# A change to a kernel

A Trainium2 kernel in raw Bass. Each change is traced through the code before it is run; then its result is given, and at the end why.

## The inputs

From the reference program:

~~~python
D_MODEL = 1024
BATCH = 1
SEQ = 128
DEPTH = 2
DEC_BATCH = 1
DEC_SEQ = 512
PAST_LEN = 128
GRID_W = 64
N_EVEN = (DEPTH + 1) // 2
N_ODD = DEPTH // 2
D_MIX = D_MODEL
D_A = D_MIX // 2
H_A = 4
DH_A = D_A // H_A
CHUNK = 128
D_RG = D_MIX // 2
H_RG = 8
BLK_RG = D_RG // H_RG
CONV_W = 4
RG_C = 8.0
HEAD_DIM = 64
N_HEADS = D_MIX // HEAD_DIM
N_KV = 4
GQA = N_HEADS // N_KV
WINDOW = 128
QBLK = 128
ROPE_BASE = 10000.0
D_FF = 4 * D_MODEL
N_MOD = 6
EPS = 1e-6
NEG_INF = -1e30
kernel_name = 'hybrid_dit_gmlp_rglru_swa_step'
~~~

The reference program's inputs, by name, type and shape:

~~~text
x_prompt: float32 [1, 128, 1024]
x_sample: float32 [1, 512, 1024]
c: float32 [1, 1024]
state_rglru: float32 [1, 1, 2, 512]
cache_k: float32 [1, 1, 128, 4, 64]
cache_v: float32 [1, 1, 128, 4, 64]
c_ctx: float32 [1024]
w_mod: float32 [2, 1024, 6144]
b_mod: float32 [2, 6144]
norm_mix_pre: float32 [2, 1024]
norm_mix_post: float32 [2, 1024]
norm_ffn_pre: float32 [2, 1024]
norm_ffn_post: float32 [2, 1024]
w_ffn_in: float32 [2, 1024, 4096]
w_ffn_out: float32 [2, 4096, 1024]
w_in_even: float32 [1, 1024, 2048]
w_out_even: float32 [1, 1024, 1024]
gmlp_norm: float32 [1, 512]
gmlp_ws: float32 [1, 4, 128, 128]
gmlp_bs: float32 [1, 4, 128]
rg_conv_w: float32 [1, 2, 4, 512]
rg_conv_b: float32 [1, 2, 512]
rg_wa: float32 [1, 2, 8, 64, 64]
rg_ba: float32 [1, 2, 512]
rg_wi: float32 [1, 2, 8, 64, 64]
rg_bi: float32 [1, 2, 512]
rg_lambda: float32 [1, 2, 512]
w_qkv: float32 [1, 1024, 1536]
w_out_odd: float32 [1, 1024, 1024]
attn_sink: float32 [1, 16]
~~~

## The kernel

This version passes the check below. Parts that the changes do not touch are left out, as marked.

~~~python
from contextlib import ExitStack
import numpy as np
import concourse.bass as bass
from concourse import mybir
P = 128
D = 1024
KD = D // P
TT = 5
TOK = TT * P
LAT = 4
FF = 4 * D
FC = FF // 512
HD = 64
NKV = 4
N_MOD = 6
RAWN = 2
RING = 6
AS = 6
EPS = 1e-6
AWAY = {(0, 4, 1, 0): "h_first", (0, 4, 1, 1): "h_second", (0, 5, 0, 1): "gates", (1, 5, 0, 1): "gates", (1, 4, 0, 0): "y_first", (1, 4, 0, 1): "gates", (1, 4, 1, 1): "y_second"}
G_MIX, G_FFN, CW, CB, BA, BI, LAM, ST, BS, NCOL = 0, 16, 32, 64, 72, 80, 88, 96, 104, 108
def schedule():
    loads, steps = [], []
    n = dict(block=0, a=0, b=0, m=0)
    def load(kind, **spec):
        blocks = 0 if kind == "mod" else 2
        if kind == "mod":
            spec["away"] = AWAY.get((spec["layer"], spec["c"], spec["half"], spec["kh"]))
        loads.append(dict(kind=kind, first=n["block"], blocks=blocks, m=n["m"], **spec))
        n["block"] += blocks
        return len(loads) - 1
    def step(kind, uses_a=0, uses_b=0, uses_m=0, frees=0, **spec):
        s = dict(kind=kind, a=n["a"], b=n["b"], m=n["m"], split=[], **spec)
        n["a"] += uses_a
        n["b"] += uses_b
        n["m"] += uses_m
        if frees:
            done = n.setdefault("freed", 0)
            s["split"] = list(range(done + RING, done + RING + frees))
            n["freed"] = done + frees
        s["frees"] = frees
        steps.append(s)
        return s
    pend = []
    def flush():
        if pend:
            kind, layer, c, half, k = pend.pop()
            step(kind, uses_m=1, layer=layer, c=c, half=half, n=k)
    cb, nread, nvec = [0], [0], [0]
    def mod(layer, c, half):
        flush()
        ld = load("mod", layer=layer, c=c, half=half, kh=0, n=nread[0], vec=None)
        load("mod", layer=layer, c=c, half=half, kh=1, n=nread[0], vec=None)
        step("mod", uses_m=1, layer=layer, c=c, half=half, ld=ld, n=cb[0])
        pend.append(("modfin", layer, c, half, cb[0]))
        cb[0] += 1
        nread[0] += 1
    def vec_load(layer, c, half):
        v = nvec[0]
        nvec[0] += 1
        ld = load("mod", layer=layer, c=c, half=half, kh=0, n=None, vec=v)
        load("mod", layer=layer, c=c, half=half, kh=1, n=None, vec=v)
        return dict(v=v, ld=ld, half=(layer, c, half))
    def vec_sum(vec):
        flush()
        step("vsum", uses_m=1, v=vec["v"], n=cb[0])
        pend.append(("vfin", *vec["half"], cb[0]))
        cb[0] += 1
    def apair(what, tile, src, col, part=None, ld=None, norm=0, kh=0):
        if ld is None:
            ld = load("acols", src=src, col=col)
        j = loads[ld]["first"]
        if part == 0:
            return step("A", uses_a=0, what=what, tile=tile, j=j, parts=(0,), fin=False, norm=norm, kh=kh), ld
        return step("A", uses_a=2, frees=2, what=what, tile=tile, j=j, parts=(1,) if part == 1 else (0, 1), fin=True, norm=norm, kh=kh), ld
    def bgroup(what, nb, t, j, ph=None):
        step("B", uses_b=1, frees=4 if t == TT - 1 else 0, what=what, nb=nb, t=t, j=j, ph=ph)
    def bhalf(src, nb, kh):
        return loads[load("bcols", src=src, col=512 * nb, kh=kh)]["first"]
    def bload(src, nb):
        j = bhalf(src, nb, 0)
        bhalf(src, nb, 1)
        return j
    tcount = [0]
    def P_(ph, t, parts=("post", "pre")):
        for part in parts:
            if (part == "post" and ph) or (part == "pre" and ph < 4):
                step(part, ph=ph, t=t, yb=n["b"] - 1)
                if part == "pre" and ph != 2 and (t < TT - 1 or not ph):
                    step("norm", ph=ph, t=t)
    def T_(ph, t, cut=True, groups=False):
        step("T", uses_m=0 if groups else 2, uses_b=2 if groups else 0, ph=ph, t=t, tm=n["m"], tb=n["b"] if groups else None, n=tcount[0])
        if cut:
            cut_()
    def cut_():
        of = next(s for s in reversed(steps) if s["kind"] == "T")
        step("cut", ph=of["ph"], t=of["t"], tm=of["tm"], tb=of["tb"], n=tcount[0])
        tcount[0] += 1
    def normed(ph, t):
        behind = 3 if ph == 2 else 2
        if t >= behind:
            T_(ph, t - behind, cut=False)
        P_(ph, t, ("post",))
        if t >= behind:
            cut_()
        P_(ph, t, ("pre",))
        if ph == 2 and t:
            step("norm", ph=ph, t=t - 1)
    def gate_out(layer, c, half):
        step("gout", q=gate_no(layer, c, half))
    def gate_in(layer, c, half):
        step("gin", q=gate_no(layer, c, half), layer=layer, c=c, half=half)
    def ffn(layer, fillers, ahead=None, vec=()):
        fill, vec = list(fillers), list(vec)
        ph = 1 if layer == 0 else 3
        def tiles(nt, part=None, ld=None):
            ld = apair("ffn", nt + 32 * layer, ("w1", layer), nt * P, part, ld, ph)[1]
            steps[-1]["by_rows"] = nt == 4 * FC - 2
            return ld
        ld = tiles(0, 0)
# ... lines 121 to 123 left out
        step("norm", ph=ph, t=TT - 1)
        cut_()
        later.update(a=n["a"], b=n["b"], m=n["m"])
        steps.append(later)
        T_(ph, TT - 1, groups=True)
        ahead_ld = load("acols", src=("w1", layer), col=2 * P)
        mod(*fill.pop(0))
        tiles(0, 1, ld)
        tiles(2, None, ahead_ld)
        for c in range(FC):
            if c + 1 < FC:
                tiles(4 * c + 4)
            l0 = load("w2", layer=layer, c=c, kh=0)
# ... lines 137 to 179 left out
    ld = load("acols", src=("w_in",), col=1536)
# ... lines 181 to 198 left out
    def rg(tile, d):
        step("rg", uses_a=2, tile=tile, d=d)
    def root(tile):
        step("root", tile=tile)
    fill = [(0, 2, 0), (0, 2, 1), (0, 3, 0), (0, 3, 1)]
    after = {("v", 0): [(rg, 0, 0)], ("v", 1): [(rg, 0, 1), (mod, *fill[0])], ("v", 2): [(root, 0)], ("v", 4): [(rg, 1, 0)],
             ("u", 0): [(rg, 1, 1), (step, "vroot"), (mod, *fill[1])], ("u", 1): [(root, 1)], ("u", 2): [(rg, 2, 0), (mod, *fill[2])],
             ("u", 3): [(rg, 2, 1)], ("u", 4): [(root, 2)]}
    for what, nb in (("v", 1), ("u", 0)):
# ... lines 208 to 216 left out
    ld = load("acols", src=("w_in",), col=1024)
# ... lines 218 to 240 left out
    for nb in (0, 1):
# ... lines 242 to 259 left out
    def unit(kind, i, **uses):
        step(kind, n=i, g=units[i][0], t=units[i][1], **uses)
    def turn(i, kts):
        step("TR", uses_m=1 if i < NKV else 0, n=i, g=units[i][0], t=units[i][1],
             kts=[kt for kt in kts if kt < len(key_tiles(units[i][1]))])
# ... lines 265 to 292 left out
    def keys_turned(t, group=None):
        k_read[t] = n["m"]
        step("kT", uses_m=1, t=t, group=group)
    for nb in (2, 0, 1):
# ... lines 297 to 333 left out
    for i in range(NKV, last + 1):
        around(i)
    def wout(nb, t, j, **spec):
        bgroup("wout", nb, t, j, ph=3)
        steps[-1].update(spec)
    j0 = bload(("w_out_odd",), 0)
    wout(0, 0, j0, pt=True)
# ... lines 341 to 343 left out
    wout(0, 1, j0, pt=True)
# ... lines 345 to 348 left out
    for nb in (0, 1):
# ... lines 350 to 355 left out
            if nb:
                normed(3, t)
    ffn(1, [(1, 5, 0), (1, 5, 1)])
    mod_step = {ld: i for i, s in enumerate(steps) if s["kind"] == "mod" for ld in (s["ld"], s["ld"] + 1)}
    mod_step.update({s["vec"][1] + s["vec"][2] // 2: i for i, s in enumerate(steps) if s.get("vec")})
    ring = [i for i, ld in enumerate(loads) if not ld.get("away")]
    owner = [i for i, ld in enumerate(loads) for _ in range(ld["blocks"])]
    pending = [(i, j) for i, s in enumerate(steps) for j in s["split"] if j < n["block"]]
    nused = 0
    for s in steps:
        s["split"], s["soon"] = [], {}
        if s["kind"] == "B" and s["frees"]:
            s["used"] = nused
            nused += 2
    groups = [i for i, s in enumerate(steps) if s["kind"] == "B"]
    behind = {i: k for i, k in zip(groups, groups[1:]) if steps[i]["what"] == steps[k]["what"]}
    at = 0
    last_qkv = [i for i, s in enumerate(steps) if s["kind"] == "B" and s["what"] == "qkv"][-1]
    last_turn = [i for i, s in enumerate(steps) if s["kind"] == "cut" and s["ph"] == 2][-2]
    last_g2 = [i for i, s in enumerate(steps) if s["kind"] == "G2" and s["layer"] == 0][-1]
    last_values = [i for i, s in enumerate(steps) if s["kind"] == "PV"][-1]
    first_gates = next(i for i, s in enumerate(steps) if s["kind"] == "A" and s["what"] == "gate")
    second_gates = [i for i, s in enumerate(steps) if s["kind"] == "A" and s["what"] == "gate"][1]
    fourth_out = [i for i, s in enumerate(steps) if s["kind"] == "B" and s["what"] == "wout"][3]
    last_inputs = [i for i, s in enumerate(steps) if s["kind"] == "rg"][-1]
    for i, j in pending:
        rank = [b for w, b in pending if w == i].index(j)
        place = last_inputs if i == first_gates else behind.get(i, i) if rank > 1 else i
        if i == last_qkv and rank > 1:
            place = last_values
        if i == last_g2 and rank > 1:
            place = last_turn
        if i == second_gates:
            place = fourth_out
        if steps[i]["kind"] == "B" and steps[i]["what"] == "wout" and steps[i]["nb"] and rank < 2:
            place = next(k for k in range(i, len(steps)) if steps[k]["kind"] == "cut" and steps[k]["t"] == TT - 1)
        at = max([at, place] + [mod_step[ld] for ld in ring[max(0, ring.index(owner[j]) - 9):max(0, ring.index(owner[j]) - (0 if loads[owner[j] - 1].get("away") else 1))] if ld in mod_step])
        steps[at]["split"].append((j, steps[i]))
# ... lines 394 to 396 left out
def gate_no(layer, c, half):
    return 4 * layer + 2 * (c == 5) + half
def key_tiles(t):
    if t == 0:
        return [0]
    return sorted([TT] + list(range(max(1, t - 1), min(LAT, t + 1) + 1)), key=key_slot)
def key_slot(k):
    return {0: 0, 1: 1, 2: 2, TT: 3, 3: 4, 4: 5}[k]
def mask_start(t):
    return {0: P, 1: 2 * P, 4: 4 * P}.get(t, 0)
def pv_steps(n):
    return sum(len(key_tiles(t)) for t in range(1, TT) for _ in range(NKV) if t * NKV + _ < n)
def hybrid_step(nc, A):
    f32, f32r, bf16 = mybir.dt.float32, mybir.dt.float32r, mybir.dt.bfloat16
    ALU, ACT, AX = mybir.AluOpType, mybir.ActivationFunctionType, mybir.AxisListType
    LOADS, STEPS = schedule()
    ctx = ExitStack()
    with ctx:
        def sb(name, shape, dt=f32):
            return ctx.enter_context(nc.sbuf_tensor(name, shape, dt))
        def alias(name, shape, dt=f32):
            with nc.sbuf_tensor(name, shape, dt) as t:
                return t
        def sem(name):
            return ctx.enter_context(nc.semaphore(name))
        X = sb("X", [P, TT, D])
        EARLY_H = alias("EARLY_H", [P, 2 * KD * TOK])
        HH = sb("HH", [P, KD, TOK], f32r)
        HL = sb("HL", [P, KD, TOK], f32r)
        WHF = alias("WHF", [P, RING * 1024])
        WH = sb("WH", [P, RING, 1024], f32r)
        WL = sb("WL", [P, RING, 1024], f32r)
        RAW = sb("RAW", [P, RAWN, 2048])
        MX = alias("MX", [P, 2 * AS * TOK])
        MXR = alias("MXR", [P, 2 * AS * TOK], f32r)
        AH = sb("AH", [P, AS, TOK], f32r)
        AL = sb("AL", [P, AS, TOK], f32r)
        ACCR = alias("ACCR", [P, TT, D], f32r)
        ACC = sb("ACC", [P, TT, D])
        GG = sb("GG", [P, 4, D])
        QS = alias("QS", [P, 2, 512], f32r)
        HF = sb("HF", [P, KD, P])
        PART = sb("PART", [P, 512])
        Q2B = sb("Q2B", [P, 512])
        GC = sb("GC", [P, 8, 2, 4])
        GCB = sb("GCB", [P, 2, 2, 2, 4])
        GCN = sb("GCN", [P, 2, 2, 2, 4])
        IDN = sb("IDN", [P, P])
        CC = sb("CC", [P, 2, KD])
        CSG = sb("CSG", [P, 2, KD])
        CL = sb("CL", [P, KD, 32])
        MODC = sb("MODC", [P, 2, 4, KD, 2])
        PC = sb("PC", [P, NCOL])
        BC = sb("BC", [P, 2, N_MOD * KD])
        STAT = sb("STAT", [P, TT, 6])
        YSQ = sb("YSQ", [P, TT, 2])
        EPSC = sb("EPSC", [P, 1])
        MARK = sb("MARK", [P, 1])
        LG = sb("LG", [P, 4, 8])
        NCL = sb("NCL", [P, 8])
        NS = sb("NS", [P, 8])
        SV = sb("SV", [P, TT, 3])
        AST = sb("AST", [P, 2, 6, 4])
        SINK = sb("SINK", [P, 16])
        NSINK = sb("NSINK", [P, 16])
        ONES = sb("ONES", [P, 32])
        PS = ctx.enter_context(nc.psum_tensor("PS", [P, 8, 512], f32))
        PSF = PS[:, :, :].rearrange("p b n -> p (b n)")
        U = ACC[:, :, 0:512]
        V = ACC[:, :, 512:1024]
        XR = MX[:, 0:2560].rearrange("p (j n) -> p j n", j=4)
        GT = MX[:, 2560:5120].rearrange("p (j n) -> p j n", j=4)
        BD = MX[:, 5120:7168].rearrange("p (w d j n) -> p w d j n", w=2, d=2, j=4)
        GMN = MX[:, 7168:7680]
        YBH, YBL = (MXR[:, c:c + 2560].rearrange("p (j n) -> p j n", j=4) for c in (0, 2560))
        YAH, YAL = ACCR[:, :, 512:1024], MXR[:, 5120:7680].rearrange("p (t n) -> p t n", t=TT)
        VSUM = [GG[:, 1 - i, :].rearrange("p (v n) -> p v n", v=2) for i in (0, 1)]
        GGF = GG[:, :, :].rearrange("p v n -> p (v n)")
        RG = [GGF[:, i * TOK:(i + 1) * TOK] for i in range(6)]
        RR, II, TH = RG[0:2], RG[2:4], RG[4:6]
        WST, WSR = HF[:, 0:4, :], HF[:, 4:8, :]
        SHEET, SHEET2 = HF[0:NCOL, 0, :], HF[0:2 * N_MOD * KD, 1, :]
        KH = AH[:, :, :].rearrange("p s n -> p (s n)")[:, 0:3072].rearrange("p (g n) -> p g n", g=NKV)
        KL = AL[:, :, :].rearrange("p s n -> p (s n)")[:, 0:3072].rearrange("p (g n) -> p g n", g=NKV)
        QK2 = GGF[:, 0:512]
        ROPE = GGF[:, 512:1024].rearrange("p (w t n) -> p w t n", w=2, t=LAT)
        KTOK = GGF[:, 1024:2048].rearrange("p (s n) -> p s n", s=4)
        Q2 = [PART[:, :], Q2B[:, :]]
        Z = GGF.rearrange("p (u h n) -> p u h n", u=2, h=4)
        XCB = sb("XCB", [P, 2 * TOK])
        XC = [XCB[:, i * TOK:(i + 1) * TOK] for i in range(2)]
        YG = XCB[:, 0:D]
        MASK = XCB[:, 0:896]
        PT_LOAD = next(i for i, ld in enumerate(LOADS) if ld.get("src") == ("w_out_odd",)) + 1
        LAST = TT * NKV - 1
        def weights_t(i, kt):
            if i < NKV:
                return ACC[:, 0, 512 * (i % 2):512 * (i % 2) + 512]
            if i == LAST and kt:
                return HF[:, 4 * (kt - 1):4 * kt, :].rearrange("p h n -> p (h n)")
            if i == LAST:
                return RAW[:, RAW_NO[PT_LOAD] % RAWN, 512 * 3:512 * 4]
            return RAW[:, RAW_NO[PT_LOAD] % RAWN, 512 * kt:512 * kt + 512]
        def vv(t):
            c = AS * TOK * (t // 3) + 3072 + 256 * (t % 3)
            return MX[:, c:c + 256]
        def k_tok(t):
            return KTOK[:, {0: 0, TT: 1}.get(t, 2 + t % 2), :]
        HALF_H = KD * TOK // 2
        EARLY = {2: MX[:, 0:2048], 3: MX[:, 2048:4096], 4: GGF[:, 0:2048],
                 5: EARLY_H[:, HALF_H:HALF_H + 2048], 6: EARLY_H[:, 3 * HALF_H:3 * HALF_H + 2048],
                 7: GGF[:, 2048:4096]}
        PLACES = dict(h_first=EARLY_H[:, 0:2048], h_second=EARLY_H[:, HALF_H:HALF_H + 2048], gates=GGF[:, 2048:4096],
                      y_first=ACC[:, 1:3, :].rearrange("p t n -> p (t n)"), y_second=ACC[:, 3:5, :].rearrange("p t n -> p (t n)"))
        EARLY.update({i: PLACES[ld["away"]] for i, ld in enumerate(LOADS) if ld.get("away")})
        RAW_NO = {ld: r for r, ld in enumerate(i for i in range(len(LOADS)) if i not in EARLY)}
        RAW_LD = sorted(RAW_NO)
        early_in = {i: sem(f"early_in{i}") for i in EARLY}
        raw_in = [sem(f"raw_in{i}") for i in range(RAWN)]
# ... lines 516 to 523 left out
        b_ready = [sem(f"b_ready{i}") for i in range(2)]
# ... lines 525 to 530 left out
        dve_done, act_done = sem("dve_done"), sem("act_done")
# ... lines 532 to 535 left out
        ysum, xsum, x_new, xn_ready, yg_ready = sem("ysum"), sem("xsum"), sem("x_new"), sem("xn_ready"), sem("yg_ready")
# ... lines 537 to 547 left out
        l1_in = [sem(f"l1_in{i}") for i in range(4)]
# ... lines 549 to 551 left out
        qk_ready, v_done = sem("qk_ready"), sem("v_done")
# ... lines 553 to 565 left out
        def upto(eng, pair, n):
            eng.wait_ge(pair[n % 2], n // 2 + 1)
        def input_ready(eng, n):
            for half in (0, 1):
                eng.wait_ge(h_lo[half], n)
        HEAD, TAIL = slice(0, 256), slice(256, TOK)
        LAST_TURNS = {s["t"]: s["m"] + 1 for s in STEPS if s["kind"] == "T" and s["ph"] == 2}
        LAST_GATES = [s["a"] + 1 for s in STEPS if s["kind"] == "A" and s["what"] == "gate"][-1]
        FIRST_OUT = next(s["b"] for s in STEPS if s["kind"] == "B" and s["what"] == "wout")
        EARLY_OUT = [s["b"] for s in STEPS if s.get("pt")]
        CHUNK_B = [s["b"] + 1 for s in STEPS if s["kind"] == "G2" and s["t"] == TT - 1]
        PV_M = [s["m"] for s in STEPS if s["kind"] == "PV"]
        KT_M = [s["m"] for s in STEPS if s["kind"] == "kT"][-1]
        SHEET_M = [s["m"] for s in STEPS if s["kind"] == "sheet"][0]
        PART_M = [s["m"] for s in STEPS if s["kind"] in ("modfin", "vfin")]
        MOD_M = [s["m"] for s in STEPS if s["kind"] in ("mod", "vsum")]
        VSUM_M = [s["m"] for s in STEPS if s["kind"] == "vsum"]
        YA_M = [s["m"] for s in STEPS if s["kind"] == "ya"]
        Q_M = [s["m"] for s in STEPS if s["kind"] == "Q"]
        TR_M = [s["m"] for s in STEPS if s["kind"] == "TR" and s["n"] < NKV]
        GATE_PART = [s["m"] for s in STEPS if s["kind"] == "modfin" and (s["layer"], s["c"]) == (1, 2)][-1]
        QKV_B = [s["b"] for s in STEPS if s["kind"] == "B" and s["what"] == "qkv"][-1]
        def xt_banks(t):
            return [PS[:, 2 * (t % 3) + q, :] for q in (0, 1)]
        def first_h(f):
            return ACC[:, :, P * f:P * f + P]
        def junk(ph):
            return XCB[:, 0:D] if ph == 0 or ph % 2 else GG[:, 0, :]
        OUT_LATE = LOADS[PT_LOAD + 1]["first"] % RING
        assert OUT_LATE + 2 <= RING
        ZX = WHF[:, 1024 * OUT_LATE:1024 * OUT_LATE + 2048].rearrange("p (h n) -> p h n", h=4)
        def weights_of(i):
            if i < NKV:
                return GGF[:, 2048 + 512 * i:2560 + 512 * i].rearrange("p (h n) -> p h n", h=4)
            return (Z[:, 0, :, :], ZX, Z[:, 1, :, :])[(i - NKV) % 3]
        def gate_of(tile):
            return (GT[:, 3, :], XR[:, 3, :], XC[0], XC[1])[tile]
        def step_done(eng, s):
            if s["kind"] == "A":
                upto(eng, a_ready, s["a"] + 1)
            elif s["kind"] == "B":
                upto(eng, b_ready, s["b"])
            elif s["kind"] == "G2":
                upto(eng, b_ready, s["b"] + 1)
# ... lines 610 to 626 left out
        def pt_bank(i, kt):
            if i >= LAST - 1:
                return PS[:, (3 * (i - LAST + 1) + kt) % 4, :]
            return PS[:, 4 + (pv_steps(i) + kt) % 2, :]
        def pt_copies(eng, copy, i, who, kts):
            for q, (unit, kt, by, _) in enumerate(PT_TILES):
                if unit == i and by == who and kt in kts:
                    upto(eng, pt_mm, q)
                    if i < LAST:
                        upto(eng, m_ready, PV_M[i - 1])
                    else:
                        eng.wait_ge(s_done, 4 * (LAST + 1))
                        upto(eng, m_ready, PV_M[LAST - NKV])
                    copy(weights_t(i, kt), pt_bank(i, kt)).then_inc(pt_ready[who], 1)
        def w_view(ld, b):
            place = raw(ld)
            k = LOADS[ld]["kind"]
            if k == "acols":
                return place.rearrange("p (k n) -> p k n", k=KD)[:, :, P * b:P * b + P]
            return place[:, 1024 * b:1024 * b + 1024]
        def ring_view(buf, ld, j):
            k = LOADS[ld]["kind"]
            if k == "acols":
                return buf[:, j % RING, :].rearrange("p (k n) -> p k n", k=KD)
            return buf[:, j % RING, :]
        BLOCK_LOAD = {}
        for i, ld in enumerate(LOADS):
            for b in range(ld["blocks"]):
                BLOCK_LOAD[ld["first"] + b] = (i, b)
        def raw_arrived(eng, ld):
            if ld in EARLY:
                eng.wait_ge(early_in[ld], 16)
            else:
                eng.wait_ge(raw_in[RAW_NO[ld] % RAWN], 16 * (RAW_NO[ld] // RAWN + 1))
# ... lines 661 to 678 left out
        def raw(i):
            return EARLY[i] if i in EARLY else RAW[:, RAW_NO[i] % RAWN, :]
        def raw_dst(i, ld):
            k = {"mod": 4, "w2": 2, "acols": KD, "bcols": 4}[ld["kind"]]
            return raw(i).rearrange("p (k n) -> p k n", k=k)
        def a_bank(a):
            base = 1024 * (a % 2) + 256
            return PSF[:, base:base + TOK]
        def m_bank(u):
            return PS[:, 6 + u % 2, :]
        def turned(s, q):
            if s["tb"] is None:
                return m_bank(s["tm"] + q), s["tm"] + q, m_ready, m_free
            return PS[:, 4 + (s["tb"] + q) % 2, :], s["tb"] + q, b_ready, b_free
        def in_bank(s):
            return s["t"] < 3 and s["ph"] % 2
        def first_rows_of(s):
            if in_bank(s):
                return m_bank(s["tm"]).rearrange("p (k n) -> p k n", k=4)
            return HF[:, 0:4, :]
        def modc(layer, c):
            return MODC[:, layer, {0: 0, 1: 1, 3: 2, 4: 3}[c], :, :]
        GATES = [nc.dram_tensor(f"gates{q}", (2, 512), f32).ap() for q in range(8)]
        block = ctx.enter_context(nc.Block())
        @block.sync
        def _(sp):
            for t in range(TT):
                rows = A["x_prompt"][0] if t == 0 else A["x_sample"][0, (t - 1) * P:t * P, :]
                sp.dma_start(X[:, t, :], rows).then_inc(x_in[t], 16)
            for i, ld in enumerate(LOADS):
                if i in EARLY:
                    place = ld.get("away")
                    if place in ("h_first", "h_second"):
                        upto(sp, a_ready, LAST_GATES)
                    elif place in ("y_first", "y_second"):
                        upto(sp, m_ready, LAST_TURNS[2 if place == "y_first" else 4])
                    elif place == "gates" and ld["c"] == 4:
                        sp.wait_ge(x_new, 2 * TT)
                    elif place == "gates" and ld["layer"] == 0:
                        upto(sp, b_ready, FIRST_OUT)
                    elif place == "gates":
                        upto(sp, pt_mm, pv_steps(LAST) - 1)
                    sp.dma_start(raw_dst(i, ld), dram_view(ld)).then_inc(early_in[i], 16)
                    continue
                if RAW_NO[i] >= RAWN:
                    old = LOADS[RAW_LD[RAW_NO[i] - RAWN]]
                    if old["kind"] == "mod" and old["vec"] is not None:
                        sp.wait_ge(vec_read, 4 * old["vec"] + 2 * old["kh"] + 2)
                    elif old["kind"] == "mod" and old["kh"] == 0:
                        sp.wait_ge(mod_read, old["n"] + 1)
                    elif old["kind"] == "mod":
                        upto(sp, m_ready, old["m"])
                    else:
                        sp.wait_ge(w_lo, old["first"] + 2)
                    if i == PT_LOAD + RAWN:
                        upto(sp, m_ready, PV_M[-1])
                sp.dma_start(raw_dst(i, ld), dram_view(ld)).then_inc(raw_in[RAW_NO[i] % RAWN], 16)
            for t in range(TT):
                sp.wait_ge(x_new, 3 * TT + t + 1)
                dst = A["y_prompt"][0] if t == 0 else A["y_sample"][0, (t - 1) * P:t * P, :]
                sp.dma_start(dst, X[:, t, :]).then_inc(stored, 16)
            sp.wait_ge(stored, 16 * (2 + TT))
            sp.wait_ge(k_out, 16)
        @block.scalar
        def _(act):
            own = [0]
            def link(ins):
                own[0] += 1
                ins.then_inc(act_done, 1)
                act.wait_ge(act_done, own[0])
# ... lines 749 to 757 left out
            act.dma_start(SINK[:, :], A["attn_sink"].broadcast_to([P, 16])).then_inc(const_in[9], 16)
            def split(s, soon=False):
                for j, freed_by in s["split"]:
                    if (j in s["soon"]) != soon:
                        continue
                    ld, b = BLOCK_LOAD[j]
                    raw_arrived(act, ld)
                    if soon:
                        act.wait_ge(w_used, s["soon"][j])
                    else:
                        step_done(act, freed_by)
                    nc.scalar.copy(ring_view(WH, ld, j), w_view(ld, b)).then_inc(w_hi, 1)
            for s in STEPS:
                k = s["kind"]
# ... lines 772 to 775 left out
                elif k == "gin":
# ... lines 777 to 781 left out
                    elif kind:
                        act.wait_ge(x_new, TT)
                    else:
                        act.wait_ge(h_sum, 4)
# ... lines 786 to 819 left out
                elif k == "pre":
                    ph, t = s["ph"], s["t"]
                    if ph:
                        act.wait_ge(x_new, (ph - 1) * TT + t + 1)
                    else:
                        act.wait_ge(x_in[t], 16)
                        act.wait_ge(consts_made, 4)
                    link(nc.scalar.activation(junk(ph), X[:, t, :], ACT.Square, accum_out=STAT[:, t, 3:4]))
                    nc.scalar.activation(STAT[:, t, 4:5], STAT[:, t, 3:4], ACT.Sqrt, scale=1.0 / D, bias=EPSC[:, :])\
                        .then_inc(xsum, 1)
                elif k == "xt":
                    act.wait_ge(xt_mm, s["t"] + 1)
                    nc.scalar.copy(ACC[:, s["t"], 512:1024], xt_banks(s["t"])[1]).then_inc(xt_hi, 1)
                elif k == "h0":
                    f = s["f"]
                    act.wait_ge(h0_mod, f + 1)
                    nc.scalar.copy(HH[:, f, :].rearrange("p (t n) -> p t n", t=TT), first_h(f)).then_inc(h0_hi, 1)
                elif k == "cut":
                    ph, t, n_ = s["ph"], s["t"], s["n"]
# ... lines 839 to 841 left out
                    if n_:
                        act.wait_ge(h_lo[1], n_)
                    act.wait_ge(mod_done, 2 * ph + 2)
                    upto(act, ready, u)
# ... lines 846 to 853 left out
                    else:
                        upto(act, free, u - 1)
                    nc.scalar.copy(HH[:, 0:4, cols], first_rows_of(s)).then_inc(h_hi, 1)
                    upto(act, free, u)
                    nc.scalar.copy(HH[:, 4:8, cols], HF[:, 4:8, :]).then_inc(h_hi, 1)
                elif k == "A" and s.get("by_rows"):
                    for i in (0, 1):
                        a, tile, n_ = s["a"] + i, s["tile"] + i, 2 * (s["tile"] // 32) + i
                        act.wait_ge(rows_mm, n_ + 1)
                        if i:
                            act.wait_ge(rows_sq, n_)
                        else:
                            act.wait_ge(sq_ready, tile)
                        nc.scalar.activation(XC[0][:, HEAD], a_bank(a)[:, HEAD], ACT.Relu).then_inc(rows_relu, 1)
                        slot, c = tile % AS, (tile - AS) // 4
                        act.wait_ge(rows_sq, n_ + 1)
                        upto(act, b_ready, CHUNK_B[c])
                        nc.scalar.copy(AH[:, slot, HEAD], XC[1][:, HEAD]).then_inc(rows_hi, 1)
                    for i in (0, 1):
                        a, tile = s["a"] + i, s["tile"] + i
# ... lines 874 to 876 left out
                        act.wait_ge(sq_ready, tile + 1)
                        nc.scalar.copy(AH[:, tile % AS, TAIL], XC[1][:, TAIL]).then_inc(a_hi, 1)
                elif k == "A" and s["fin"]:
                    if s["what"] == "xr" and s["tile"] == 2:
                        upto(act, m_ready, SHEET_M)
                        act.dma_start(WSR, A["gmlp_ws"][0].rearrange("h p q -> p h q")).then_inc(wst_in, 16)
                    for i in (0, 1):
                        a, tile = s["a"] + i, s["tile"] + i
                        act.wait_ge(a_ready[a % 2], a // 2 + 1)
                        if s["what"] == "xr":
                            nc.scalar.copy(XR[:, tile, :], a_bank(a)).then_inc(a_free[a % 2], 1)
                        elif s["what"] == "gate":
                            if tile == 1:
# ... lines 890 to 894 left out
                        else:
# ... lines 896 to 900 left out
                            if tile >= AS:
                                upto(act, b_ready, CHUNK_B[c])
                            nc.scalar.copy(AH[:, slot, :], XC[1]).then_inc(a_hi, 1)
                elif k == "ybh":
                    for tile in (s["tile"], s["tile"] + 1):
                        act.wait_ge(yb_made, tile + 1)
                        nc.scalar.copy(YBH[:, tile, :], GT[:, tile, :]).then_inc(yb_hi, 1)
                elif k == "rg":
                    j, d = s["tile"], s["d"]
# ... lines 910 to 929 left out
                elif k == "B":
# ... lines 931 to 933 left out
                    if s["what"] == "v":
                        act.wait_ge(b_ready[b % 2], b // 2 + 1)
                        nc.scalar.activation(V[:, s["t"], :], bank, ACT.Gelu_apprx_tanh).then_inc(b_free[b % 2], 1)
                        act.wait_ge(b_free[b % 2], b // 2 + 1)
                        link(nc.scalar.activation(U[:, s["t"], :], V[:, s["t"], :], ACT.Square, accum_out=SV[:, s["t"], 0:1]))
                    elif s["what"] == "wout":
                        t, nb = s["t"], s["nb"]
                        act.wait_ge(b_ready[b % 2], b // 2 + 1)
                        dst = STAT[:, t, 0:1] if nb else YSQ[:, t, 0:1]
                        scratch = PART[:, :] if s["ph"] == 3 and nb == 0 else junk(1)[:, 0:512]
                        nc.scalar.activation(scratch, bank, ACT.Square, accum_out=dst).then_inc(y_squared, 1)
                        act.wait_ge(y_squared, TT * (s["ph"] - 1) + TT * nb + t + 1)
                        if nb == 0:
                            link(nc.scalar.activation(YSQ[:, t, 1:2], YSQ[:, t, 0:1], ACT.Identity, scale=1.0 / D, bias=EPSC[:, :]))
                    elif s["what"] == "u":
                        act.wait_ge(b_ready[b % 2], b // 2 + 1)
                        nc.scalar.activation(U[:, s["t"], :], bank, ACT.Gelu_apprx_tanh).then_inc(b_free[b % 2], 1)
                    elif s["what"] == "qkv" and s["nb"] == 2:
                        act.wait_ge(b_ready[b % 2], b // 2 + 1)
                        nc.scalar.copy(vv(s["t"]), PS[:, 4 + b % 2, 256:512]).then_inc(v_done, 1)
                elif k == "l1in":
                    upto(act, b_ready, CHUNK_B[FC - 1])
                    act.wait_ge(x_new, 2 * TT)
                    for first, src, n_ in ((0, 4, 1), (1, 0, 3), (4, 3, 3)):
                        act.dma_start(MASK[:, P * first:P * (first + n_)], A["mask"][:, P * src:P * (src + n_)]).then_inc(l1_in[0], 16)
                    act.dma_start(ROPE, A["rope"].rearrange("p (w t n) -> p w t n", w=2, t=LAT)).then_inc(l1_in[1], 16)
                    act.dma_start(k_tok(TT), A["cache_k"][0, 0].rearrange("p g d -> p (g d)")).then_inc(l1_in[2], 16)
                    act.dma_start(vv(TT), A["cache_v"][0, 0].rearrange("p g d -> p (g d)")).then_inc(l1_in[3], 16)
                elif k == "vroot":
                    act.wait_ge(act_done, own[0])
                    nc.scalar.activation(SV[:, :, 1:2], SV[:, :, 0:1], ACT.Sqrt, scale=1.0 / 512, bias=EPSC[:, :]).then_inc(vs_ready, 1)
                elif k == "kT":
                    u, c = s["m"], P * key_slot(s["t"])
                    act.wait_ge(m_ready[u % 2], u // 2 + 1)
                    nc.scalar.copy(KH[:, :, c:c + P], m_bank(u).rearrange("p (g n) -> p g n", g=NKV)).then_inc(k_hi, 1)
                elif k == "kvout":
                    upto(act, b_free, s["group"])
                    act.dma_start(A["new_k"].rearrange("p g d -> p (g d)"), k_tok(0)).then_inc(k_out, 16)
                    act.wait_ge(v_done, 1)
                    act.dma_start(A["new_v"].rearrange("p g d -> p (g d)"), vv(0)).then_inc(stored, 16)
                elif k == "exps":
                    i, z = s["n"], s["n"] % 2
# ... lines 976 to 983 left out
                elif k == "TR" and s["n"] < NKV:
# ... lines 985 to 987 left out
                    if i > 1:
                        upto(act, m_ready, PV_M[i - 2])
                    nc.scalar.copy(weights_t(i, 0), m_bank(u)).then_inc(m_free[u % 2], 1)
                elif k == "TR":
                    if s["n"] == NKV:
                        act.wait_ge(w_lo, LOADS[PT_LOAD]["first"] + 2)
                    pt_copies(act, nc.scalar.copy, s["n"], 1, s["kts"])
                elif k == "PV":
# ... lines 996 to 1002 left out
        def _(pool):
            def query_split(i):
                g, t = i % NKV, i // NKV
                if i > 1:
                    upto(pool, m_ready, Q_M[i - 2])
                q = ACC[:, t, 256 * g:256 * g + 256].rearrange("p (h d) -> p h d", h=4)
                hi, lo = (Q2[i % 2].rearrange("p (h w d) -> p h w d", h=4, w=2)[:, :, w, :] for w in (0, 1))
                nc.gpsimd.tensor_copy(hi.bitcast(f32r), q).then_inc(q_hi, 1)
                pool.wait_ge(q_hi, i + 1)
                nc.gpsimd.tensor_tensor(lo, q, hi, ALU.subtract).then_inc(q_split, 1)
            for s in STEPS:
# ... lines 1014 to 1027 left out
                if k == "Q" and s["n"] < LAST:
                    g, t = (s["n"] + 1) % NKV, (s["n"] + 1) // NKV
                    if t:
                        pool.wait_ge(qk_ready, LAT * (1 + g // 2) + t)
                    query_split(s["n"] + 1)
                if k == "exps" and 3 in s["heads"]:
# ... lines 1034 to 1057 left out
        def _(dve):
            own = [0]
            V_ = nc.vector
            def link(ins):
                own[0] += 1
                ins.then_inc(dve_done, 1)
                dve.wait_ge(dve_done, own[0])
# ... lines 1065 to 1071 left out
            def scans(d, j):
                seg = lambda lo, hi: slice(lo, hi) if d == 0 else slice(hi - 1, lo - 1 if lo else None, -1)
                link(V_.tensor_tensor_scan(TH[d][:, seg(0, P)], RR[d][:, seg(0, P)], II[d][:, seg(0, P)], 0.0, ALU.mult, ALU.add))
                link(V_.tensor_tensor_scan(TH[d][:, seg(P, TOK)], RR[d][:, seg(P, TOK)], II[d][:, seg(P, TOK)],
                                           PC[:, ST + 4 * d + j:ST + 4 * d + j + 1], ALU.mult, ALU.add))
                end = P - 1 if d == 0 else 0
                V_.tensor_copy(NS[:, 4 * d + j:4 * d + j + 1], TH[d][:, end:end + 1]).then_inc(h_ready, 1)
            def remainder(i):
                u, g, t = PV_M[i], i % NKV, i // NKV
                dve.wait_ge(mix_hi, i + 1)
                cols = slice(t * P, t * P + P)
                V_.tensor_tensor(HL[:, 2 * g:2 * g + 2, cols], m_bank(u)[:, 0:256].rearrange("p (k n) -> p k n", k=2),
                                 HH[:, 2 * g:2 * g + 2, cols].bitcast(f32), ALU.subtract).then_inc(m_free[u % 2], 1)
# ... lines 1085 to 1101 left out
            def y_in_acc(s):
                if s["ph"] % 2:
                    upto(dve, b_free, s["yb"])
                    upto(dve, b_free, s["yb"] - TT)
                else:
                    upto(dve, b_free, s["yb"] - 1)
                    upto(dve, b_free, s["yb"])
# ... lines 1109 to 1240 left out
                    if s["what"] == "xr" and s["fin"] and s["tile"] == 2:
# ... lines 1242 to 1280 left out
                        upto(dve, a_free, s["of"] + tile - pair[0])
# ... lines 1282 to 1464 left out
        def _(pe):
            MM = nc.tensor.matmul
            TR = nc.tensor.transpose
            def split3(out, w, x, first, last):
                (wh, wl), (xh, xl) = w, x
                MM(out, wh, xh, start=first, stop=False)
                MM(out, wh, xl, start=False, stop=False)
                return MM(out, wl, xh, start=False, stop=last)
            def a_acquire(a):
                if a >= 2:
                    pe.wait_ge(a_free[a % 2], a // 2)
            def b_acquire(b):
                if b >= 2:
                    pe.wait_ge(b_free[b % 2], b // 2)
            def m_acquire(u):
                if u >= 2:
                    pe.wait_ge(m_free[u % 2], u // 2)
            RANGE = ((0, 256), (256, TOK))
            def first_rows(i, j, kts):
                wh = WH[:, j % RING, :].rearrange("p (k n) -> p k n", k=KD)
                wl = WL[:, j % RING, :].rearrange("p (k n) -> p k n", k=KD)
                for kt in kts:
                    pe.wait_ge(h0_lo, kt + 1)
                    for c0, c1 in RANGE:
                        ins = split3(a_bank(i)[:, c0:c1], (wh[:, kt, :], wl[:, kt, :]), (HH[:, kt, c0:c1], HL[:, kt, c0:c1]),
                                     kt == 0, kt == KD - 1)
                return ins
# ... lines 1492 to 1749 left out
                    def transposed(kt):
                        q = base + kt
                        if i == LAST - 1 or (i == LAST and kt == 0):
                            pe.wait_ge(z_ready, 4 * (LAST + 1))
                        elif i == LAST or q >= 2:
                            _, _, by, count = PT_TILES[q - (4 if i == LAST else 2)]
                            pe.wait_ge(pt_ready[by], count)
                        for h in range(4):
                            ins = TR(pt_bank(i, kt)[:, P * h:P * h + P], weights_of(i)[:, h, P * kt:P * kt + P], IDN[:, :])
                        ins.then_inc(pt_mm[q % 2], 1)
                    def values(kt, u):
                        if i < NKV:
                            upto(pe, m_free, TR_M[i])
                        else:
                            _, _, by, count = PT_TILES[base + kt]
                            pe.wait_ge(pt_ready[by], count)
                        pt = weights_t(i, kt).rearrange("p (a s n) -> p s a n", a=2, s=2)
                        for par in (0, 1):
                            ins = MM(PS[64 * par:64 * par + 64, 6 + u % 2, 0:256], vv(keys[kt])[:, HD * g:HD * g + HD],
                                     pt[:, par, :, :], start=(kt == 0), stop=(kt == len(keys) - 1))
                        return ins
# ... lines 1771 to 1789 left out
_W = ["x_prompt", "x_sample", "c", "cache_k", "cache_v", "c_ctx", "w_mod", "b_mod", "norm_mix_post", "norm_ffn_post",
# ... lines 1791 to 1800 left out
    mask = np.concatenate([zero, zero, nxt, zero, prev, zero, nxt], 1).astype(np.float32)
# ... lines 1802 to 1804 left out
    row, col = (pos // grid).astype(np.float32)[:, None] * inv, (pos % grid).astype(np.float32)[:, None] * inv
    cos = np.concatenate([np.cos(row), np.cos(row), np.cos(col), np.cos(col)], 1)
    sin = np.concatenate([-np.sin(row), np.sin(row), -np.sin(col), np.sin(col)], 1)
    rope = np.stack([cos, sin]).reshape(2, LAT, P, HD).transpose(2, 0, 1, 3).reshape(P, -1).astype(np.float32)
    return dict(ident=np.eye(P, dtype=np.float32), sel=sel, mask=mask, rope=np.ascontiguousarray(rope))
def kernel(**inputs):
# ... lines 1811 to 1820 left out
    A = {n: nc.dram_tensor(f"in_{n}", a.shape, mybir.dt.from_np(a.dtype), kind="ExternalInput").ap() for n, a in arrays.items()}
    for n, shape in outs.items():
        A[n] = nc.dram_tensor(f"out_{n}", shape, mybir.dt.float32, kind="ExternalOutput").ap()
# ... lines 1824 to 1829 left out
~~~

## The check

Each version is built for the chip and then run in the instruction-level simulator with its race detector on. The run must end, and the outputs must be finite and agree with the reference within bounds. A version can fail by a data race, a semaphore race, a deadlock, NaN or inf, wrong values, a read of memory that it has not written, or a refusal by the build. The simulator fills memory that was never written with NaN and refuses most reads of bytes that still belong to an earlier tile.

## Change 1, to the kernel above

~~~diff
--- before.py
+++ after.py
@@ -17,7 +17,7 @@
 RING = 6
 AS = 6
 EPS = 1e-6
-AWAY = {(0, 4, 1, 0): "h_first", (0, 4, 1, 1): "h_second", (0, 5, 0, 1): "gates", (1, 5, 0, 1): "gates", (1, 4, 0, 0): "y_first", (1, 4, 0, 1): "gates", (1, 4, 1, 1): "y_second"}
+AWAY = {(0, 4, 1, 0): "h_first", (0, 4, 1, 1): "h_second", (0, 5, 0, 1): "gates", (1, 5, 0, 1): "gates", (0, 5, 1, 0): "a_first", (0, 5, 1, 1): "a_second", (1, 5, 1, 0): "a_first", (1, 5, 1, 1): "a_second", (1, 4, 0, 0): "y_first", (1, 4, 0, 1): "gates", (1, 4, 1, 1): "y_second"}
 G_MIX, G_FFN, CW, CB, BA, BI, LAM, ST, BS, NCOL = 0, 16, 32, 64, 72, 80, 88, 96, 104, 108
 def schedule():
     loads, steps = [], []
@@ -55,6 +55,17 @@
         pend.append(("modfin", layer, c, half, cb[0]))
         cb[0] += 1
         nread[0] += 1
+    def mod_pair(one, two):
+        flush()
+        for layer, c, half in (one, two):
+            ld = load("mod", layer=layer, c=c, half=half, kh=0, n=nread[0], vec=None)
+            load("mod", layer=layer, c=c, half=half, kh=1, n=nread[0], vec=None)
+            step("mod", uses_m=1, layer=layer, c=c, half=half, ld=ld, n=cb[0])
+            pend.append(("modfin", layer, c, half, cb[0]))
+            cb[0] += 1
+            nread[0] += 1
+        kind, layer, c, half, k = pend.pop(0)
+        step(kind, uses_m=1, layer=layer, c=c, half=half, n=k)
     def vec_load(layer, c, half):
         v = nvec[0]
         nvec[0] += 1
@@ -98,10 +109,11 @@
         tcount[0] += 1
     def normed(ph, t):
         behind = 3 if ph == 2 else 2
+        early = ph == 2 and t == TT - 1
         if t >= behind:
-            T_(ph, t - behind, cut=False)
+            T_(ph, t - behind, cut=early)
         P_(ph, t, ("post",))
-        if t >= behind:
+        if t >= behind and not early:
             cut_()
         P_(ph, t, ("pre",))
         if ph == 2 and t:
@@ -127,7 +139,7 @@
         steps.append(later)
         T_(ph, TT - 1, groups=True)
         ahead_ld = load("acols", src=("w1", layer), col=2 * P)
-        mod(*fill.pop(0))
+        mod_pair(fill.pop(0), fill.pop(0))
         tiles(0, 1, ld)
         tiles(2, None, ahead_ld)
         for c in range(FC):
@@ -359,6 +371,7 @@
     mod_step = {ld: i for i, s in enumerate(steps) if s["kind"] == "mod" for ld in (s["ld"], s["ld"] + 1)}
     mod_step.update({s["vec"][1] + s["vec"][2] // 2: i for i, s in enumerate(steps) if s.get("vec")})
     ring = [i for i, ld in enumerate(loads) if not ld.get("away")]
+    third_pairs = [i for i, ld in enumerate(loads) if ld.get("src", ("",))[0] == "w1" and ld["col"] == 4 * P]
     owner = [i for i, ld in enumerate(loads) for _ in range(ld["blocks"])]
     pending = [(i, j) for i, s in enumerate(steps) for j in s["split"] if j < n["block"]]
     nused = 0
@@ -371,6 +384,7 @@
     behind = {i: k for i, k in zip(groups, groups[1:]) if steps[i]["what"] == steps[k]["what"]}
     at = 0
     last_qkv = [i for i, s in enumerate(steps) if s["kind"] == "B" and s["what"] == "qkv"][-1]
+    second_cut = [i for i, s in enumerate(steps) if s["kind"] == "cut" and s["ph"] == 2][1]
     last_turn = [i for i, s in enumerate(steps) if s["kind"] == "cut" and s["ph"] == 2][-2]
     last_g2 = [i for i, s in enumerate(steps) if s["kind"] == "G2" and s["layer"] == 0][-1]
     last_values = [i for i, s in enumerate(steps) if s["kind"] == "PV"][-1]
@@ -383,8 +397,10 @@
         place = last_inputs if i == first_gates else behind.get(i, i) if rank > 1 else i
         if i == last_qkv and rank > 1:
             place = last_values
-        if i == last_g2 and rank > 1:
-            place = last_turn
+        if owner[j] in third_pairs:
+            place = next(k for k, s in enumerate(steps) if s["kind"] == "A" and s["what"] == "ffn" and s["fin"] and s["j"] == j - j % 2 - 4)
+        if i == last_g2 and rank:
+            place = last_turn if rank > 1 else second_cut
         if i == second_gates:
             place = fourth_out
         if steps[i]["kind"] == "B" and steps[i]["what"] == "wout" and steps[i]["nb"] and rank < 2:
@@ -506,7 +522,8 @@
         EARLY = {2: MX[:, 0:2048], 3: MX[:, 2048:4096], 4: GGF[:, 0:2048],
                  5: EARLY_H[:, HALF_H:HALF_H + 2048], 6: EARLY_H[:, 3 * HALF_H:3 * HALF_H + 2048],
                  7: GGF[:, 2048:4096]}
-        PLACES = dict(h_first=EARLY_H[:, 0:2048], h_second=EARLY_H[:, HALF_H:HALF_H + 2048], gates=GGF[:, 2048:4096],
+        PLACES = dict(a_first=MX[:, 2 * TOK:2 * TOK + 2048], a_second=MX[:, (AS + 2) * TOK:(AS + 2) * TOK + 2048],
+                      h_first=EARLY_H[:, 0:2048], h_second=EARLY_H[:, HALF_H:HALF_H + 2048], gates=GGF[:, 2048:4096],
                       y_first=ACC[:, 1:3, :].rearrange("p t n -> p (t n)"), y_second=ACC[:, 3:5, :].rearrange("p t n -> p (t n)"))
         EARLY.update({i: PLACES[ld["away"]] for i, ld in enumerate(LOADS) if ld.get("away")})
         RAW_NO = {ld: r for r, ld in enumerate(i for i in range(len(LOADS)) if i not in EARLY)}
@@ -571,6 +588,7 @@
         HEAD, TAIL = slice(0, 256), slice(256, TOK)
         LAST_TURNS = {s["t"]: s["m"] + 1 for s in STEPS if s["kind"] == "T" and s["ph"] == 2}
         LAST_GATES = [s["a"] + 1 for s in STEPS if s["kind"] == "A" and s["what"] == "gate"][-1]
+        LAST_OUT = [[s["b"] for s in STEPS if s["kind"] == "B" and s["what"] == "wout" and s["ph"] == ph][-1] for ph in (1, 3)]
         FIRST_OUT = next(s["b"] for s in STEPS if s["kind"] == "B" and s["what"] == "wout")
         EARLY_OUT = [s["b"] for s in STEPS if s.get("pt")]
         CHUNK_B = [s["b"] + 1 for s in STEPS if s["kind"] == "G2" and s["t"] == TT - 1]
@@ -713,7 +731,15 @@
                     elif place in ("y_first", "y_second"):
                         upto(sp, m_ready, LAST_TURNS[2 if place == "y_first" else 4])
                     elif place == "gates" and ld["c"] == 4:
+                        upto(sp, b_ready, CHUNK_B[FC - 1])
                         sp.wait_ge(x_new, 2 * TT)
+                        for first, src, n_ in ((0, 4, 1), (1, 0, 3), (4, 3, 3)):
+                            sp.dma_start(MASK[:, P * first:P * (first + n_)], A["mask"][:, P * src:P * (src + n_)]).then_inc(l1_in[0], 16)
+                        sp.dma_start(ROPE, A["rope"].rearrange("p (w t n) -> p w t n", w=2, t=LAT)).then_inc(l1_in[1], 16)
+                        sp.dma_start(k_tok(TT), A["cache_k"][0, 0].rearrange("p g d -> p (g d)")).then_inc(l1_in[2], 16)
+                        sp.dma_start(vv(TT), A["cache_v"][0, 0].rearrange("p g d -> p (g d)")).then_inc(l1_in[3], 16)
+                    elif place in ("a_first", "a_second"):
+                        upto(sp, b_ready, LAST_OUT[ld["layer"]])
                     elif place == "gates" and ld["layer"] == 0:
                         upto(sp, b_ready, FIRST_OUT)
                     elif place == "gates":
@@ -948,17 +974,10 @@
                     elif s["what"] == "u":
                         act.wait_ge(b_ready[b % 2], b // 2 + 1)
                         nc.scalar.activation(U[:, s["t"], :], bank, ACT.Gelu_apprx_tanh).then_inc(b_free[b % 2], 1)
-                    elif s["what"] == "qkv" and s["nb"] == 2:
-                        act.wait_ge(b_ready[b % 2], b // 2 + 1)
-                        nc.scalar.copy(vv(s["t"]), PS[:, 4 + b % 2, 256:512]).then_inc(v_done, 1)
-                elif k == "l1in":
-                    upto(act, b_ready, CHUNK_B[FC - 1])
-                    act.wait_ge(x_new, 2 * TT)
-                    for first, src, n_ in ((0, 4, 1), (1, 0, 3), (4, 3, 3)):
-                        act.dma_start(MASK[:, P * first:P * (first + n_)], A["mask"][:, P * src:P * (src + n_)]).then_inc(l1_in[0], 16)
-                    act.dma_start(ROPE, A["rope"].rearrange("p (w t n) -> p w t n", w=2, t=LAT)).then_inc(l1_in[1], 16)
-                    act.dma_start(k_tok(TT), A["cache_k"][0, 0].rearrange("p g d -> p (g d)")).then_inc(l1_in[2], 16)
-                    act.dma_start(vv(TT), A["cache_v"][0, 0].rearrange("p g d -> p (g d)")).then_inc(l1_in[3], 16)
+                    elif s["what"] == "qkv" and s["nb"] == 2 and s["t"]:
+                        for of in (b - 1, b) if s["t"] == 1 else (b,):
+                            act.wait_ge(b_ready[of % 2], of // 2 + 1)
+                            nc.scalar.copy(vv(s["t"] - (b - of)), PS[:, 4 + of % 2, 256:512]).then_inc(v_done, 1)
                 elif k == "vroot":
                     act.wait_ge(act_done, own[0])
                     nc.scalar.activation(SV[:, :, 1:2], SV[:, :, 0:1], ACT.Sqrt, scale=1.0 / 512, bias=EPSC[:, :]).then_inc(vs_ready, 1)
~~~

### Trace

1. The diff, in order.
- `AWAY`: `(0,5,1,*)` and `(1,5,1,*)` go to `a_first` and `a_second`, so four mod loads leave the RAW ring.
- `mod_pair`: two mods, then the first `modfin`; the second stays in `pend`. It touches m banks, `PART` and the read counters.
- `normed`: for ph 2, t = 4, `cut_()` moves before `post`.
- `ffn`: the pair replaces one `mod`.
- `third_pairs`, `second_cut`: the steps at which ring blocks are split.
- `PLACES`: two spans of MX. `LAST_OUT`: the last `wout` group of ph 1 and of ph 3.
- SP: MASK, ROPE, `k_tok(TT)` and `vv(TT)` loads move here from ACT's `l1in`. The a places wait on `LAST_OUT`.
- ACT: the `vv(0)` copy is deferred to t = 1; `l1in` is removed.

2. Extent of the new places. TOK = 640 and AS = 6, so MX has 7680 columns, AH is 0:3840 and AL is 3840:7680. `a_first` is 1280:3328 and `a_second` is 5120:7168. Both start at slot 2 of their half and end inside slot 5. In layer 0, tiles 0 and 1 write slots 0 and 1 (0:1280 and 3840:5120), so they stay clear. Each span holds 2048 fp32, which is what `raw_dst` needs for k = 4.

3. Are the old bytes of MX dead when the a loads start? In layer 0 they are YBH, YBL and YAL, the operands of `wout`. In layer 1 they are KH, KL and `vv`, read before the last output projection. The load does `upto(sp, b_ready, LAST_OUT[ld["layer"]])`. The Trainium skill's TensorE page says matmuls start and complete in program order, so that group's semaphore covers earlier PE reads. PE's reads are covered in both layers.

4. Can tile 2 overwrite slot 2 while mod (0,5,1) is still read? The kh = 1 half is a PE read that precedes tile 2's matmuls, and ACT waits on `a_ready`. The kh = 0 half has the separate signal `mod_read`. ACT's AH write follows DVE's square. If DVE is the kh = 0 reader, its program places that read first. The reading lines are left out, so no fault is claimed.

5. `mod_pair` by hand. Suppose mod one has bank u; mod two has u+1, modfin one u+2 and modfin two a later number. `n` runs k, k+1, and `nread` advances once per mod. `pend.pop(0)` removes the first, leaving one entry for the next `flush()`. Does the second mod wait for modfin one through PART? The PART writer and the m_free increments are left out, so a cycle is neither shown nor excluded.

6. `third_pairs`. With w1 column 0 at block J, column 2P is J+2 and column 4P is J+4. For j = J+4 and J+5, `j - j % 2 - 4` gives J when J is even; every non-mod load adds two blocks, so it is. The `fin` step with that j is `tiles(0, 1, ld)`, before the step for tile 4. The slot was last held by J-2, J-1, freed by the last `wout`, and `step_done(act, freed_by)` still waits for it. This closes. `second_cut` stays ahead of `last_turn`, so the `max` keeps the order.

7. The early cut. At ph 2, t = 4, `T_(1)` is now followed by its cut, then `post(4)` and `pre(4)`. One T is cut once, and `tcount` still advances once. This closes.

8. The `vv` copies. At t = 0 nothing is copied. At t = 1, `of` takes b-1 and b, giving `vv(0)` and `vv(1)`; t = 2 to 4 copy one each, so `v_done` still totals 5. The PE can run group t = 1 in the other bank. DVE's wait on `v_done` and the place of `kvout` are left out, so a cycle is possible but not shown.

9. The moved DMAs: what did ACT order that SP does not? ROPE is `GGF[:, 512:1024]`, the second half of `GG[:, 0, :]`. For ph 2, `junk(ph)` returns `GG[:, 0, :]`, and `pre` writes it with `ACT.Square`. So ROPE's bytes are scratch for every ph 2 `pre`.

10. The counts. `pre` at ph 2, t = 4 waits `x_new >= (2-1)*5 + 4 + 1 = 10`. SP waits `sp.wait_ge(x_new, 2 * TT)`, also 10. The same increment therefore releases both the Square and the ROPE DMA. Formerly ACT issued the DMA itself, and each Square was wrapped in `link`, which waits on `act_done`, so an earlier `pre` was complete.

11. Does another SP wait cover it? `CHUNK_B[FC - 1]` is PE's end of the FFN, which comes before the residual update, so it does not. The preceding load `(1,4,0,0)` waits on `LAST_TURNS[2]`. T(2) needs its normed rows and the m banks of T(1), one of which cut(1) frees. Cut(1) comes before `pre(4)`, and by step 7 even before `post(4)`. That wait does not include `pre(4)` either.

12. A correction to the certainty of step 11: SP also passes earlier RAW loads, whose `w_lo` or `m_ready` waits may reach past ACT's `pre(4)`. Their exact places in LOADS are left out. No printed wait closes the pair. The neighbouring gates load into 2048:4096 never met this scratch.

13. The other moved targets. MASK is in XCB, which ph 2 `pre` does not use. `k_tok(TT)` is GGF 1280:1536, outside `GG[:, 0, :]`. `vv(TT)` is MX 7424:7680, in AL slot 5; the last FFN group's `b_ready` covers its PE reads. Moving the issue to SP also puts ROPE behind T(2)'s wait; t = 0 needs no ROPE, as it has only LAT tiles.

14. Weighing. The split placement closes on the printed waits; for the a places step 4 claims no fault. Possible cycles in steps 5 and 8 rest on unseen lines. The most concrete exposure is SP's ROPE DMA against ACT's Square into `GG[:, 0, :]`, both released by `x_new = 10`. The forecast is a data race, with real doubt because an earlier RAW wait on SP may order the pair.

Verdict before the run: it fails with a data race (chance of passing: 42 in 100).

### Result

The version failed with a data race.

~~~text
RaceCondition: Single-core race (core 0)
WRITE(GG) without proper synchronization with prior op WRITE(GG) which is Activation instruction #381, but this WRITE is only synchronized with Activation instructions through #380. The current op is SDMA packets on HWDGE queue of SP (qSPDynamicHW) engines 0,1,2,3,4,5,6,7,8,9,10,11,12,13,14,15 (#92 on engine 0).
Prior Instruction I-1235 : ACT Activation wait:S[x_new]>=10 out=[dt.float32@GG_set:[[4096, 128], [1, 1024]], dt.float32@STAT_set+27:[[30, 128], [1, 1]]] in=[dt.float32@X_set+4096:[[5120, 128], [1, 1024]], 0, 1, 0] func=ActivationFunctionType.Square  update:S[act_done]++1
Current Instruction I-222 :  SP DMACopy out=[dt.float32@GG_set+512:[[4096, 128], [1, 512]]] in=[dt.float32@in_rope_set:[[512, 128], [1, 512]]] queue=qSPDynamicHW mode=Copy oob_is_err=True cce_op=AluOpType.bypass single_packet=False ant_dge_precooked=True  update:S[l1_in1]+=16
~~~

## Trying a fix

Steps 9 to 11 found this fault: Activation #381, I-1235, is the Square released by `x_new>=10`, and I-222 is the ROPE DMA. SP must wait for ACT's fifteenth `xsum`, from the Sqrt behind that linked Square; `3 * TT` counts the `pre` steps of phases 0 to 2.

~~~diff
--- before.py
+++ after.py
@@ -734,4 +734,5 @@
                         upto(sp, b_ready, CHUNK_B[FC - 1])
                         sp.wait_ge(x_new, 2 * TT)
+                        sp.wait_ge(xsum, 3 * TT)
                         for first, src, n_ in ((0, 4, 1), (1, 0, 3), (4, 3, 3)):
                             sp.dma_start(MASK[:, P * first:P * (first + n_)], A["mask"][:, P * src:P * (src + n_)]).then_inc(l1_in[0], 16)
~~~

The fifteenth `xsum` follows the wait on `act_done` for the Square, so the ROPE write comes after it. A new cycle is unlikely: the message shows the Square issued before the ROPE DMA, and its Sqrt needs nothing from SP. The count rests on no left-out line incrementing `xsum`. Races of the moved MASK or cache loads, or a cycle through the deferred `vv(0)` copy, may still have been hidden, but the odds favour a pass. Chance of passing: 77 in 100.

The patched version passed the check.

The run confirms that the `xsum` wait orders the Square before the ROPE write, and that no cycle or second fault stood behind it in the check; the patched version was not run on a chip. The patch cures the fault and keeps the whole change. Standing before the MASK loop, it also holds back the MASK DMAs, which need no such order; the line directly before the ROPE DMA would serve too.

## Why change 1 failed

An increment that releases two engines does not by itself order them against each other. The rule follows from the code; the Trainium skill's page "Trainium Architecture — The Big Picture" says that the engines synchronize only through semaphores. Before the change ACT issued the DMA itself, and `link` held it until an earlier Square had finished; that `l1in` followed `pre(4)` is likely. On a chip a late Square could overwrite the loaded ROPE.

The trace in hindsight. The forecast was right. Steps 9 and 10 decided it, and step 11 rightly excluded `CHUNK_B[FC - 1]` and `LAST_TURNS[2]`.

Step 12 left open whether earlier RAW waits on SP reach past `pre(4)`; the result settles that they do not. Steps 4, 5, 8 and 12 rested in part on left-out lines. The possible cycles of steps 5 and 8 do not occur in the check: the patched version keeps `mod_pair` and the deferred `vv` copy and passes.

To carry over. When a DMA moves from a compute engine's queue to another engine's, list the first engine's earlier reads and writes of the destination, and find a wait that covers the completion of the last of them; a wait for the same count that released that access does not.
